# A change to a kernel

A Trainium2 kernel in raw Bass. Each change is traced through the code before it is run; then its result is given, and at the end why.

## The inputs

From the reference program:

~~~python
D_MODEL = 1024
BATCH = 1
SEQ = 512
DEPTH = 2
CHUNK = 64
D_CONV = D_MODEL // 4
CONV_WIDTH = 31
SB_HEAD_DIM = 64
D_SB = D_MODEL // 2
N_SB_HEADS = D_SB // SB_HEAD_DIM
RET_HEAD_DIM = 64
D_RET = D_MODEL // 4
N_RET_HEADS = D_RET // RET_HEAD_DIM
D_MIX = D_CONV + D_SB + D_RET
D_IN_PROJ = 2 * D_CONV + 3 * D_SB + 4 * D_RET
D_FF = ((8 * D_MODEL // 3 + 127) // 128) * 128
Q_BLOCK = 128
ROPE_BASE = 10000.0
EPS = 1e-6
DEPTH_2 = 1
MLA_WIDTH = D_MODEL // 2
MLA_V_DIM = 64
MLA_HEADS = MLA_WIDTH // MLA_V_DIM
MLA_QK_NOPE = 64
MLA_QK_ROPE = 32
MLA_Q_RANK = D_MODEL // 4
MLA_KV_RANK = D_MODEL // 8
ROPE_THETA = 10000.0
GDN_WIDTH = D_MODEL // 4
GDN_HEAD_DIM = 64
GDN_HEADS = GDN_WIDTH // GDN_HEAD_DIM
GDN_CONV = 4
POOL_WIDTH = D_MODEL - MLA_WIDTH - GDN_WIDTH
POOL_WINDOWS = (2, 4, 8, 16)
POOL_GROUPS = 4
POOL_GROUP_DIM = POOL_WIDTH // POOL_GROUPS
MIX_WIDTH = MLA_WIDTH + GDN_WIDTH + POOL_WIDTH
IN_PROJ_DIM = sum(IN_SIZES)
N_GROUPS = 4
EXPERTS_PER_GROUP = 8
def setup_inputs(seed=0):
    out = dict(first_inputs(seed))
    for name, value in second_inputs(seed + 1).items():
        if name != "x":
            out[name + "_2"] = value
    return out
def setup_inputs(seed=0):
    import zlib
    import numpy as np
    out = dict(_drawn_inputs(seed))
    spreads = {}
    factors = {'ffn1_norm': 2.707,
     'conv_ln_g': 4.112,
     'conv_ln_b': 4.161,
     'ret_norm_g': 4.755,
     'ffn2_norm': 3.888,
     'mla_q_norm_2': 8.0,
     'mla_kv_norm_2': 6.815,
     'gdn_out_norm_2': 17.42,
     'pool_scale_2': 9.701,
     'router_b_group_2': 26.716,
     'router_b_expert_2': 6.724}
    for name, (base, spread) in spreads.items():
        noise = np.random.default_rng([zlib.crc32(name.encode()), seed]).standard_normal(out[name].shape)
        drawn = base * np.exp(spread * noise) if base else spread * noise
        out[name] = __import__('jax').numpy.asarray(drawn.astype(out[name].dtype))
    for name, factor in factors.items():
        out[name] = (out[name] * factor).astype(out[name].dtype)
    return out
~~~

## The kernel

This version passes the check below. Parts that the changes do not touch are left out, as marked.

~~~python
from contextlib import ExitStack
import concourse.bass as bass
import numpy as np
from concourse import mybir
F32 = mybir.dt.float32
U32 = mybir.dt.uint32
ACT = mybir.ActivationFunctionType
ALU = mybir.AluOpType
AXX = mybir.AxisListType.X
P = 128
T = 512
D = 1024
KD = D // P
NT = T // P
DEPTH = 2
FF = 2816
KF = FF // P
CW = 256
SLOT = KD * CW
NSLOT = 5
HEAD = 64
CHUNK = 64
SB_HEADS = 8
RET_HEADS = 4
CONV_TAPS = 31
PAD = CONV_TAPS - 1
MLA_HEADS = 8
NOPE, ROPE = 64, 32
QK = NOPE + ROPE
GDN_HEADS = 4
GDN_TAPS = 4
POOL_WINDOWS = (2, 4, 8, 16)
EXPERTS = 32
GROUPS = 4
PER_GROUP = EXPERTS // GROUPS
ALPHA = 2 ** 0.25
RMS_EPS, LN_EPS = 1e-6, 1e-5
BIG = 1e30
def constant_tables():
    i = np.arange(P)
    row, col = i[:, None], i[None, :]
    same64 = (row // 64) == (col // 64)
    t = {}
    t["ident"] = np.eye(P)
    t["ones"] = np.ones((P, P))
    t["sum64"] = same64 * 1.0
    t["mean64"] = same64 / 64.0
    t["centre64"] = np.eye(P) - same64 / 64.0
    t["neg_suffix"] = -1.0 * (row >= col)
    t["neg_ones"] = -np.ones((P, P))
    t["swap64"] = np.where(same64, np.where(row == col + 32, -1.0 * (col % 64 < 32), 0.0)
                           + np.where(row == col - 32, 1.0 * (col % 64 >= 32), 0.0), 0.0)
    r, c = row - NOPE, col - NOPE
    inside = (r >= 0) & (r < ROPE) & (c >= 0) & (c < ROPE)
    t["swap32"] = np.where(inside, np.where(r == c + 16, -1.0 * (c < 16), 0.0)
# ... lines 56 to 59 left out
    for lv in range(6):
        s = 2 ** lv
        t[f"level{lv}"] = 1.0 * (((col // s) % 2 == 1) & (row // s == col // s - 1))
    pos = np.arange(T, dtype=np.float32)
    inv = (1.0 / (np.float32(10000.0) ** (np.arange(32, dtype=np.float32) / np.float32(32)))).astype(np.float32)
    ang = (pos[None, :] * inv[i % 32][:, None]).astype(np.float32)
    t["cos64"], t["sin64"] = np.cos(ang.astype(np.float64)), np.sin(ang.astype(np.float64))
    inv = (np.float32(10000.0) ** (-np.arange(0, 32, 2, dtype=np.float32) / np.float32(32))).astype(np.float32)
    ang = (pos[None, :] * inv[i % 16][:, None]).astype(np.float32)
    t["cos32"], t["sin32"] = np.cos(ang.astype(np.float64)), np.sin(ang.astype(np.float64))
    tt = np.arange(T)[None, :]
    for h in range(RET_HEADS):
        gamma = 1.0 - 2.0 ** (-5.0 - h)
        t[f"decay{h}"] = np.where(tt // CHUNK >= row // CHUNK, gamma ** np.abs(tt - row), 0.0) * HEAD ** -0.5
    for g in range(2):
        win = np.array([POOL_WINDOWS[2 * g + (p >= 64)] for p in range(P)])[:, None]
        t[f"inv_count{g}"] = 1.0 / np.minimum(tt + 1, win)
    t["rms_eps"] = np.full((P, 1), RMS_EPS)
    t["ln_eps"] = np.full((P, 1), LN_EPS)
    t["one"] = np.ones((P, 1))
    t["expert_id"] = np.tile(np.arange(EXPERTS)[None, :], (P, 1))
    t["pad"] = np.full((P, 4), -BIG)
    return {k: np.asarray(v, np.float32) for k, v in t.items()}
def offsets(widths):
    at, out = 0, {}
    for name, w in widths:
        out[name] = (at, at + w)
        at += w
    return out, at
CONSTS = constant_tables()
CONST_AT, CONST_W = offsets([(k, v.shape[1]) for k, v in CONSTS.items()])
PARAM_AT, PARAM_W = offsets([
    ("ffn1_norm", DEPTH * KD), ("mix_norm", DEPTH * KD), ("ffn2_norm", DEPTH * KD), ("final_norm", KD),
    ("conv_w", DEPTH * 2 * CONV_TAPS), ("conv_b", DEPTH * 2), ("conv_ln_g", DEPTH * 2),
    ("conv_ln_b", DEPTH * 2), ("ret_norm_g", DEPTH * 2),
    ("c", KD), ("b_mod", 6 * KD), ("q_norm", 2), ("kv_norm", 1), ("gdn_conv", 6 * GDN_TAPS),
    ("gdn_g", 1), ("pool_scale", 2), ("pool_w", 128), ("router_w", KD * (GROUPS + EXPERTS)),
    ("ln1_g", KD), ("ln1_b", KD), ("ln2_g", KD), ("ln2_b", KD)])
ROW_AT, ROW_W = offsets([("dt_bias", GDN_HEADS), ("a_log", GDN_HEADS), ("router_b", GROUPS + EXPERTS)])
class Queue:
    def __init__(self, sem):
        self.sem, self.count, self.steps, self.reached = sem, 0, [], {}
    def wait(self, *marks):
        for sem, value in marks:
            if value > self.reached.get(id(sem), 0):
                self.reached[id(sem)] = value
                self.steps.append(lambda e, s=sem, v=value: e.wait_ge(s, v))
    def do(self, op, *marks):
        self.wait(*marks)
        self.count += 1
        self.steps.append(lambda e: op(e).then_inc(self.sem, 1))
        return self.sem, self.count
    def quiet(self, op, *marks):
        self.wait(*marks)
        self.steps.append(op)
    @property
    def last(self):
        return (self.sem, self.count)
class Buffer:
    def __init__(self, ap):
        self.ap, self.free = ap, ()
    def release(self, *marks):
        self.free = marks
class Rotation:
    def __init__(self, aps):
        self.buffers, self.n = [Buffer(a) for a in aps], 0
    def take(self):
        b = self.buffers[self.n % len(self.buffers)]
        self.n += 1
        assert b.free is not None, "taken before its readers are queued"
        out = Buffer(b.ap)
        out.free, b.free = b.free, None
        out.release = lambda *marks, b=b: setattr_free(b, marks)
        return out
def setattr_free(b, marks):
    b.free = marks
def build(nc, io, stages=None):
    with ExitStack() as ctx:
        def sbuf(name, shape, dt=F32):
            return ctx.enter_context(nc.sbuf_tensor(name, shape, dt))
        def sem(name):
            return ctx.enter_context(nc.semaphore(name))
        x = sbuf("x", [P, KD, T])
        h = sbuf("h", [P, KD, T])
        ring = sbuf("ring", [P, NSLOT, SLOT])
        arena = sbuf("arena", [P, 48 * T])
# ... lines 146 to 148 left out
        small = sbuf("small", [P, 512])
        psum = ctx.enter_context(nc.psum_tensor("psum", [P, 8, T], F32))
        V, A, PE, G = (Queue(sem(f"{n}_done")) for n in ("vector", "scalar", "tensor", "gpsimd"))
        S = Queue(sem("sync_unused"))
        slot_full = [sem(f"slot{i}_full") for i in range(NSLOT)]
        s_const, s_x, s_out = sem("const_loaded"), sem("x_loaded"), sem("out_stored")
        def tile(i, n=1):
            return arena[:, i * T:(i + n) * T]
        def K(name, a=0, b=None):
            lo, hi = CONST_AT[name]
            return const[:, lo + a:(hi if b is None else lo + b)]
        def W(name, a=0, b=None):
            lo, hi = PARAM_AT[name]
            return param[:, lo + a:(hi if b is None else lo + b)]
        banks = Rotation([psum[:, i, :] for i in range(8)])
        def mm(out, lhsT, rhs, start, stop, *marks, last=False, loose=False):
            def op(e):
                return e.matmul(out, lhsT, rhs, start=start, stop=stop, skip_group_check=loose)
            return PE.do(op, *marks) if last else PE.quiet(op, *marks)
        def act(out, in_, func, *marks, scale=1.0, bias=0.0, accum=None):
            if accum is not None:
                return A.do(lambda e: e.activation(out, in_, func, bias=bias, scale=scale, accum_out=accum), *marks)
            return A.do(lambda e: e.activation(out, in_, func, bias=bias, scale=scale), *marks)
        def tt(out, a, b, op, *marks, q=V):
            return q.do(lambda e: e.tensor_tensor(out, a, b, op), *marks)
        def ts(out, a, s1, s2, op0, op1, *marks, q=V):
            if op1 is None:
                return q.do(lambda e: e.tensor_scalar(out, a, s1, None, op0), *marks)
            return q.do(lambda e: e.tensor_scalar(out, a, s1, s2, op0, op1), *marks)
        def stt(out, a, s, b, op0, op1, *marks):
            return V.do(lambda e: e.scalar_tensor_tensor(out=out, in0=a, scalar=s, in1=b, op0=op0, op1=op1), *marks)
        def copy(out, a, *marks, q=V):
            if q is A:
                return act(out, a, ACT.Copy, *marks)
            return q.do(lambda e: e.tensor_copy(out, a), *marks)
        def fence():
            marks = [q.last for q in (V, A, PE, G) if q.count]
            for q in (V, A, PE, G):
                q.wait(*[m for m in marks])
        loads = [0]
        slot_free = [()] * NSLOT
        def load(src, width=SLOT):
            i = loads[0] % NSLOT
            use = loads[0] // NSLOT + 1
            loads[0] += 1
            assert slot_free[i] is not None, "slot filled before its readers are queued"
            S.wait(*slot_free[i])
            slot_free[i] = None
            S.steps.append(lambda e: e.dma_start(ring[:, i, 0:width], src).then_inc(slot_full[i], 16))
            return i, (slot_full[i], 16 * use)
        def done_with(i, *marks):
            slot_free[i] = marks
        def inv_root(out, ss, n, eps, *marks):
            m = act(out, ss, ACT.Ln, *marks, scale=1.0 / n, bias=K(eps)[0:out.shape[0]])
            return act(out, out, ACT.Exp, m, scale=-0.5)
        def sigmoid_of(buf, src, *marks):
            return act(buf, src, ACT.Sigmoid, *marks)
        def silu_of(buf, src, *marks):
            return act(buf, src, ACT.Silu, *marks)
        S.steps.append(lambda e: e.dma_start(const[:, :], io["consts"]).then_inc(s_const, 16))
        S.steps.append(lambda e: e.dma_start(param[:, :], io["params"]).then_inc(s_const, 16))
        S.steps.append(lambda e: e.dma_start(rowp[:, :], io["rows"]).then_inc(s_const, 16))
        S.steps.append(lambda e: e.dma_start(x[:, :, :], io["xT"].rearrange("(t p) n -> p t n", p=P)).then_inc(s_x, 16))
        for q in (V, A, PE, G):
            q.wait((s_const, 48), (s_x, 16))
        temps = Rotation([tile(i) for i in range(40, 48)])
        sums = Rotation([sbuf(f"square_sum{i}", [P, T])[:, :] for i in range(2)])
        class SquareSum:
            def __init__(self, n, stat="ones"):
                self.n, self.k, self.stat = n, 0, stat
                self.acc = temps.take() if n == 1 else sums.take()
            def add(self, src, *marks):
                self.k += 1
                if self.k == 1:
# ... lines 223 to 228 left out
            def flush(self):
# ... lines 230 to 232 left out
                self.acc.release(self.mark)
        def rms_to_h(stats, gain, at):
            stats.flush()
            r = temps.take()
# ... lines 237 to 241 left out
            return marks
        def project(out, kt_n, lhs, rhs, *marks, rhs_marks=None):
            for kt in range(kt_n):
                extra = (rhs_marks[kt],) if rhs_marks else ()
                m = mm(out, lhs(kt), rhs(kt), kt == 0, kt == kt_n - 1, *(marks if kt == 0 else ()), *extra,
                       last=kt == kt_n - 1)
            return m
# ... lines 249 to 257 left out
        def mod_step(j, ready):
# ... lines 259 to 263 left out
            done_with(i, m)
            mod_waiting.append((j, acc, m))
        def mod_columns():
            if not mod_waiting:
                return
            b = banks.take()
            for at, (j, acc, m) in enumerate(mod_waiting):
                for n in range(2):
                    mark = mm(b.ap[:, 2 * at + n:2 * at + n + 1], acc.ap[:, n * P:(n + 1) * P], K("one"), True, True, m,
                              *b.free, last=True)
                acc.release(mark)
            j0, n = mod_waiting[0][0], len(mod_waiting)
            m = tt(mod[:, 2 * j0:2 * (j0 + n)], b.ap[:, 0:2 * n], W("b_mod", 2 * j0, 2 * (j0 + n)), ALU.add, mark)
            b.release(m)
            mod_waiting.clear()
            mod_marks.append(m)
        def ffn(h_ready, w_in, w_out, stats, aside=None):
            hid_ready = []
            for j in range(FF // CW):
# ... lines 283 to 303 left out
            for j in range(D // CW):
                bb = [banks.take(), banks.take()]
                for k0 in range(0, KF, KD):
# ... lines 307 to 320 left out
                    done_with(i, m)
        def mixer1(layer, h_ready, stats):
            w_in, w_out = io["mix_w_in"][layer], io["mix_w_out"][layer]
            gate_b, q_sb, k_sb, v_sb, q_r, k_r, v_r, g_r, acc = 20, 0, 4, 8, 12, 14, 16, 18, 20
# ... lines 325 to 343 left out
            def keep(dst, q=A, scale=1.0):
                def take(n, b, m):
                    if scale == 1.0:
                        mk = copy(tile(dst + n), b.ap, m, q=q)
                    else:
                        mk = act(tile(dst + n), b.ap, ACT.Copy, m, scale=scale)
                    b.release(mk)
                    ready[dst + n] = mk
                return take
# ... lines 353 to 370 left out
                def keep_v(t, b, m, j=j):
                    mk = copy(tile(v_sb + t)[:, j * CW:(j + 1) * CW], b.ap[:, 0:CW], m, q=A)
                    b.release(mk)
                    ready["v_sb", t, j] = mk
                proj_N(6 + j, keep_v)
            def rotate(dst):
                def take(n, b, m):
                    plain = temps.take()
                    mp = copy(plain.ap, b.ap, m, *plain.free, q=A)
                    b.release(mp)
                    sw = banks.take()
                    ms = mm(sw.ap, K("swap64"), plain.ap, True, True, mp, *sw.free, last=True)
                    m1 = tt(tile(dst + n), plain.ap, K("cos64"), ALU.mult, mp)
                    turned = temps.take()
                    m2 = tt(turned.ap, sw.ap, K("sin64"), ALU.mult, ms, *turned.free)
                    sw.release(m2)
                    plain.release(m1, ms)
                    m3 = tt(tile(dst + n), tile(dst + n), turned.ap, ALU.add, m1, m2)
                    turned.release(m3)
                    ready[dst + n] = m3
# ... lines 391 to 393 left out
            def keep_vr(t, b, m):
                mk = copy(arena[:, v_r * T + t * CW:v_r * T + (t + 1) * CW], b.ap[:, 0:CW], m, q=A)
                b.release(mk)
                ready["v_r", t] = mk
# ... lines 398 to 414 left out
            def conv_some(n):
                for _ in range(n):
                    next(conv, None)
# ... lines 418 to 421 left out
            def head_rows(i):
                return slice(HEAD * (i % 2), HEAD * (i % 2) + HEAD)
# ... lines 424 to 431 left out
            def sb_scores(i):
# ... lines 433 to 449 left out
                return bb, sp, before_only(sp.ap, ms), ms
            def sb_mix(i, bb, sp, sp_ready, z_read):
                rows = head_rows(i)
                w = turns[2].take()
# ... lines 454 to 516 left out
                    m = mm(mean.ap, K("ones"), tile(acc + n), n == 0, n == 1, ready["conv", n], *mean.free, last=True)
# ... lines 518 to 574 left out
        def residual(d, b, m, stats):
            mx = tt(x[:, d, :], b.ap, x[:, d, :], ALU.add, m)
            b.release(mx)
            stats.add(x[:, d, :], mx)
        def out_project(w_out, y_ready, take, stats):
            for j in range(D // CW):
                i, full = load(w_out[j])
# ... lines 582 to 587 left out
        def mixer2(h_ready):
# ... lines 589 to 591 left out
            PP = 16
# ... lines 593 to 599 left out
            m_pads = (V.do(lambda e: e.memset(gpad[:, :, 0:GDN_TAPS - 1], 0.0)),
                      V.do(lambda e: e.memset(ppad[:, :, 0:PP], 0.0)))
            def proj(i, full, n, m_rows, take, at=None, rows=None):
                b = banks.take()
                c0 = n * P if at is None else at
# ... lines 605 to 609 left out
            def keep(dst, name, q=A):
                def take(n, b, m):
                    mk = copy(dst(n), b.ap, m, *m_pads, q=q)
                    b.release(mk)
                    ready[name, n] = mk
                return take
# ... lines 616 to 622 left out
            def keep_kr(n, b, m):
                mk = copy(kr.ap[NOPE:QK, :], b.ap[NOPE:QK, :], m, *kr.free, q=A)
                b.release(mk)
                ready["kr"] = mk
# ... lines 627 to 813 left out
            def cols(a):
                return small[:, a:a + 16]
# ... lines 816 to 842 left out
            AT, QKT, TT, UU, XX = 38, 42, 6, 20, 10
            BT = (24, 25, 26, 14)
# ... lines 845 to 888 left out
            for lv in range(6):
                for hd in range(GDN_HEADS):
                    B_, X_ = tile(BT[hd]), tile(XX + hd)
                    T_, U_ = tile(TT + hd), tile(UU + hd)
# ... lines 893 to 932 left out
                                      s=tile(src + f)[:, t * P:(t + 1) * P]: e.transpose(o, s, K("ident")), *b.free)
# ... lines 934 to 1029 left out
        def layer_norm(marks, gain, shift):
            mean = banks.take()
            for k in range(KD):
                m = mm(mean.ap, K("ones"), x[:, k, :], k == 0, k == KD - 1, marks[k], *mean.free, last=True)
            mu = Buffer(tile(39))
            m = act(mu.ap, mean.ap, ACT.Copy, m, V.last, scale=-1.0 / D)
            mean.release(m)
            var = SquareSum(KD)
            for k in range(KD):
                mc_ = tt(x[:, k, :], x[:, k, :], mu.ap, ALU.add, m)
                var.add(x[:, k, :], mc_)
            var.flush()
            r = temps.take()
            m = inv_root(r.ap, var.bank.ap, D, "ln_eps", var.mark, *r.free)
            var.bank.release(m)
            out = []
            for k in range(KD):
                m1 = stt(x[:, k, :], x[:, k, :], W(gain, k, k + 1), r.ap, ALU.mult, ALU.mult, m)
                out.append(ts(x[:, k, :], x[:, k, :], W(shift, k, k + 1), None, ALU.add, None, m1))
            r.release(out[-1])
            return out
        def modulate(x_ready, which):
            sh, sc = which * 3 * KD, which * 3 * KD + KD
            return [ts(h[:, k, :], x[:, k, :], mod[:, sc + k:sc + k + 1], mod[:, sh + k:sh + k + 1], ALU.mult, ALU.add,
                       x_ready[k], PE.last) for k in range(KD)]
        def gated(d, src, which, m, release=None):
            gt = which * 3 * KD + 2 * KD + d
            s = temps.take()
            m = ts(s.ap, src, mod[:, gt:gt + 1], None, ALU.mult, None, m, *s.free)
            if release:
                release(m)
            m = stt(x[:, d, :], x[:, d, :], ALPHA, s.ap, ALU.mult, ALU.add, m)
            s.release(m)
            return m
        def moe(h_ready):
            y = lambda d: tile(d)
            wsel = tile(8)
            nat = small[:, 320:448]
            m_rows = None
            for t in range(NT):
                b = banks.take()
                for k in range(KD):
                    mm(b.ap[:, 0:36], h[:, k, t * P:(t + 1) * P], W("router_w", 36 * k, 36 * k + 36), k == 0, False,
                       h_ready[k], *b.free)
                m = mm(b.ap[:, 0:36], K("ones")[0:1, :], rowp[0:1, 8:44], False, True, last=True)
                g8, top, e_ = nat[:, 0:8], nat[:, 8:16], nat[:, 16:24]
                m1 = copy(g8[:, 0:4], b.ap[:, 0:4], m)
                m1 = copy(g8[:, 4:8], K("pad"), m1)
                m1 = V.do(lambda e: e.max(top, g8), m1)
                idx = small[:, 448:456].bitcast(U32)
                m1 = V.do(lambda e: e.max_index(idx, top, g8), m1)
                gi, gp, ng = nat[:, 24:25], nat[:, 25:26], nat[:, 26:27]
                m1 = copy(gi, idx[:, 0:1], m1)
                m1 = ts(ng, top[:, 0:1], -1.0, None, ALU.mult, None, m1)
                m1 = act(e_[:, 0:4], g8[:, 0:4], ACT.Exp, m1, bias=ng, accum=gp)
                m1 = V.do(lambda e: e.reciprocal(gp, gp), m1)
                lg, keep_ = nat[:, 32:64], nat[:, 64:96]
                m1 = ts(nat[:, 27:28], gi, float(PER_GROUP), None, ALU.mult, None, m1)
                m1 = ts(keep_, K("expert_id"), nat[:, 27:28], None, ALU.subtract, None, m1)
                m1 = ts(lg, keep_, 0.0, None, ALU.is_ge, None, m1)
                m1 = ts(keep_, keep_, float(PER_GROUP), None, ALU.is_lt, None, m1)
                m1 = tt(keep_, keep_, lg, ALU.mult, m1)
                m1 = ts(lg, keep_, 1.0, BIG, ALU.subtract, ALU.mult, m1)
                m1 = tt(keep_, keep_, b.ap[:, 4:36], ALU.mult, m1)
                b.release(m1)
                m1 = tt(lg, lg, keep_, ALU.add, m1)
                m1 = V.do(lambda e: e.max(top, lg), m1)
                m1 = V.do(lambda e: e.max_index(idx, top, lg), m1)
                i2, d2 = nat[:, 28:30], nat[:, 30:31]
                m1 = copy(i2, idx[:, 0:2], m1)
                m1 = tt(d2, top[:, 1:2], top[:, 0:1], ALU.subtract, m1)
                m1 = act(d2, d2, ACT.Exp, m1)
                w1, w2 = nat[:, 96:97], nat[:, 97:98]
                m1 = ts(w1, d2, 1.0, None, ALU.add, None, m1)
                m1 = V.do(lambda e: e.reciprocal(w1, w1), m1)
                m1 = tt(w1, w1, gp, ALU.mult, m1)
                m1 = tt(w2, w1, d2, ALU.mult, m1)
                m1 = ts(lg, K("expert_id"), i2[:, 0:1], w1, ALU.is_equal, ALU.mult, m1)
                m1 = ts(keep_, K("expert_id"), i2[:, 1:2], w2, ALU.is_equal, ALU.mult, m1)
                m1 = tt(lg, lg, keep_, ALU.add, m1)
                b = banks.take()
                m = PE.do(lambda e, b=b: e.transpose(b.ap[0:EXPERTS, 0:P], lg, K("ident")), m1, *b.free)
                m_rows = copy(wsel[0:EXPERTS, t * P:(t + 1) * P], b.ap[0:EXPERTS, 0:P], m)
                b.release(m_rows)
                V.wait(m_rows)
            sel_t = Rotation([tile(9)[0:EXPERTS, i * P:(i + 1) * P] for i in range(4)])
            actt = Rotation([tile(10 + i) for i in range(6)])
            y_ready = [None] * KD
            held = None
            def down(e, slots, hid):
                i, full = slots
                for d in range(KD):
                    b = banks.take()
                    for k in range(2):
                        m = mm(b.ap, ring[:, i, k * D + d * P:k * D + (d + 1) * P], hid[k][0].ap, k == 0, k == 1, full,
                               hid[k][1], *b.free, last=True)
                    if e == 0:
                        y_ready[d] = copy(y(d), b.ap, m)
                    else:
                        y_ready[d] = tt(y(d), b.ap, y(d), ALU.add, m, y_ready[d])
                    b.release(y_ready[d])
                for k in range(2):
                    hid[k][0].release(m)
                done_with(i, m)
            for e in range(EXPERTS):
                ig, fg = load(io["moe_gate"][e])
                iu, fu = load(io["moe_up"][e])
                s = sel_t.take()
                m = ts(s.ap, K("ones")[0:EXPERTS, :], K("ident")[0:EXPERTS, e:e + 1], None, ALU.mult, None, *s.free, q=G)
                wb = banks.take()
                m = mm(wb.ap, s.ap, wsel[0:EXPERTS, :], True, True, m, m_rows, *wb.free, last=True)
                s.release(m)
                wbs = temps.take()
                m_w = copy(wbs.ap, wb.ap, m, *wbs.free, q=A)
                wb.release(m_w)
                hid = []
                for n in range(2):
                    bg, bu = banks.take(), banks.take()
                    mg = project(bg.ap, KD, lambda k: ring[:, ig, k * CW + n * P:k * CW + n * P + P],
                                 lambda k: h[:, k, :], fg, *bg.free)
                    mu = project(bu.ap, KD, lambda k: ring[:, iu, k * CW + n * P:k * CW + n * P + P],
                                 lambda k: h[:, k, :], fu, *bu.free)
                    s, a_ = temps.take(), actt.take()
                    m = silu_of(s.ap, bg.ap, mg, *s.free)
                    bg.release(m)
                    m = tt(s.ap, bu.ap, s.ap, ALU.mult, m, mu)
                    bu.release(m)
                    m = tt(a_.ap, s.ap, wbs.ap, ALU.mult, m, m_w, *a_.free, q=G)
                    s.release(m)
                    hid.append((a_, m))
                wbs.release(m)
                done_with(ig, mg)
                done_with(iu, mu)
                if held:
                    down(*held)
                held = (e, load(io["moe_down"][e]), hid)
            down(*held)
            return y_ready
        def run():
            stats = SquareSum(KD)
            for k in range(KD):
                stats.add(x[:, k, :])
            c_ready = mod_start()
            for layer in range(DEPTH):
                hr = rms_to_h(stats, "ffn1_norm", layer * KD)
                stats = SquareSum(KD)
                aside = None
                if layer == 0:
                    def aside(j):
                        mod_columns()
                        for n in range(24 * j // 11, 24 * (j + 1) // 11):
                            mod_step(n, c_ready)
                ffn(hr, io["ffn1_in"][layer], io["ffn1_out"][layer], stats, aside)
                if layer == 0:
                    mod_columns()
# ... lines 1185 to 1210 left out
            hr = modulate(xr, 0)
            V.wait(hr[-1])
            nonlocal_temps(45, 48)
            y_ready = mixer2(hr)
            fence()
            nonlocal_temps(40, 48)
            if stage("mixed"):
                for k in range(KD):
                    copy(x[:, k, :], h[:, k, :])
                return
            xr = [None] * KD
            def take(d, b, m):
                xr[d] = gated(d, b.ap, 0, m, b.release)
            out_project(io["w_out2"], y_ready, take, None)
            xr = layer_norm(xr, "ln1_g", "ln1_b")
            if stage("ln1"):
                return
            hr = modulate(xr, 1)
            fence()
            ym = moe(hr)
            xr = [gated(d, tile(d), 1, ym[d]) for d in range(KD)]
            layer_norm(xr, "ln2_g", "ln2_b")
        def nonlocal_temps(a, b):
            temps.buffers, temps.n = [Buffer(tile(i)) for i in range(a, b)], 0
        seen = {}
        mod_marks = []
        def stage(name):
            seen[name] = seen.get(name, 0) + 1
            return stages == f"{name}.{seen[name]}"
        run()
        S.wait(V.last)
        S.steps.append(lambda e: e.dma_start(io["outT"].rearrange("(t p) n -> p t n", p=P), x[:, :, :]).then_inc(s_out, 16))
        S.wait((s_out, 16))
        block = ctx.enter_context(nc.Block())
        @block.sync
        def _(e):
            for s in S.steps:
                s(e)
        @block.scalar
        def _(e):
            for s in A.steps:
                s(e)
        @block.vector
        def _(e):
            for s in V.steps:
                s(e)
        @block.gpsimd
        def _(e):
            for s in G.steps:
                s(e)
        @block.tensor
        def _(e):
            for s in PE.steps:
                s(e)
def column_chunks(w):
    *lead, k, n = w.shape
    w = w.reshape(*lead, k // P, P, n // CW, CW)
    w = np.moveaxis(w, -2, -4)
    return np.ascontiguousarray(np.swapaxes(w, -3, -2)).reshape(*lead, n // CW, P, k // P * CW)
def feature_columns(v):
    v = np.asarray(v)
    return v.reshape(-1, P).T
def pack(i):
    a = {k: np.asarray(v) for k, v in i.items()}
    w2 = a["w_in_2"][0]
    perm = np.concatenate([np.arange(0, 384), np.arange(320, 416), np.arange(1440, 1448), np.arange(0, 24),
                           np.arange(416, 1440), np.arange(1448, 1704)])
    params = {
        "ffn1_norm": feature_columns(a["ffn1_norm"]), "mix_norm": feature_columns(a["mix_norm"]),
        "ffn2_norm": feature_columns(a["ffn2_norm"]), "final_norm": feature_columns(a["final_norm"]),
        "conv_w": a["conv_w"].reshape(DEPTH, CONV_TAPS, 2, P).transpose(3, 0, 2, 1).reshape(P, -1),
        "conv_b": feature_columns(a["conv_b"]), "conv_ln_g": feature_columns(a["conv_ln_g"]),
        "conv_ln_b": feature_columns(a["conv_ln_b"]), "ret_norm_g": feature_columns(a["ret_norm_g"]),
        "c": feature_columns(a["c_2"]), "b_mod": feature_columns(a["b_mod_2"]),
        "q_norm": feature_columns(a["mla_q_norm_2"]), "kv_norm": feature_columns(a["mla_kv_norm_2"]),
        "gdn_conv": a["gdn_conv_2"][0].reshape(GDN_TAPS, 6, P).transpose(2, 1, 0).reshape(P, -1),
        "gdn_g": np.concatenate([a["gdn_out_norm_2"][0]] * 2)[:, None],
        "pool_scale": feature_columns(a["pool_scale_2"]),
        "pool_w": a["pool_w_2"][0].reshape(2, 2, 64, 64).transpose(1, 2, 0, 3).reshape(P, 128),
        "router_w": np.concatenate([a["router_w_group_2"][0], a["router_w_expert_2"][0]], 1)
        .reshape(KD, P, 36).transpose(1, 0, 2).reshape(P, -1),
        "ln1_g": feature_columns(a["ln1_g_2"]), "ln1_b": feature_columns(a["ln1_b_2"]),
        "ln2_g": feature_columns(a["ln2_g_2"]), "ln2_b": feature_columns(a["ln2_b_2"]),
    }
    return {
        "xT": np.ascontiguousarray(a["x"][0].T),
        "consts": np.concatenate(list(CONSTS.values()), 1),
        "params": np.ascontiguousarray(np.concatenate([params[k] for k in PARAM_AT], 1)),
        "rows": np.concatenate([a["gdn_dt_bias_2"][0], a["gdn_a_log_2"][0], a["router_b_group_2"][0],
                                a["router_b_expert_2"][0]])[None, :],
        "ffn1_in": column_chunks(a["ffn1_w_in"]), "ffn1_out": column_chunks(a["ffn1_w_out"]),
        "mix_w_in": column_chunks(a["mix_w_in"]), "mix_w_out": column_chunks(a["mix_w_out"]),
        "ffn2_in": column_chunks(a["ffn2_w_in"]), "ffn2_out": column_chunks(a["ffn2_w_out"]),
        "w_mod": column_chunks(a["w_mod_2"][0]),
        "w_in2": column_chunks(w2[:, perm]),
        "w_uq": np.ascontiguousarray(a["mla_w_uq_2"][0].reshape(2, P, MLA_HEADS * QK).transpose(1, 0, 2)).reshape(P, -1),
        "w_ukv": np.ascontiguousarray(a["mla_w_ukv_2"][0]),
        "w_out2": column_chunks(a["w_out_2"][0]),
        "moe_gate": column_chunks(a["moe_w_gate_2"][0])[:, 0],
        "moe_up": column_chunks(a["moe_w_up_2"][0])[:, 0],
        "moe_down": np.ascontiguousarray(a["moe_w_down_2"][0].reshape(EXPERTS, 2, P, D).transpose(0, 2, 1, 3))
        .reshape(EXPERTS, P, 2 * D),
    }
def kernel(**inputs):
    import concourse.bacc as bacc
    from concourse.bass_utils import run_bass_kernel_spmd
    nc = bacc.Bacc("TRN2", target_bir_lowering=False, num_devices=1)
    arrays = pack(inputs)
    io = {k: nc.dram_tensor(k, v.shape, mybir.dt.from_np(v.dtype), kind="ExternalInput").ap() for k, v in arrays.items()}
    io["outT"] = nc.dram_tensor("outT", (D, T), F32, kind="ExternalOutput").ap()
    build(nc, io)
    r = run_bass_kernel_spmd(nc, [arrays], core_ids=[0])
    return np.ascontiguousarray(np.asarray(r.results[0]["outT"]).T)[None]
~~~

## The check

Each version is built for the chip and then run in the instruction-level simulator with its race detector on. The run must end, and the outputs must be finite and agree with the reference within bounds. A version can fail by a data race, a semaphore race, a deadlock, NaN or inf, wrong values, a read of memory that it has not written, or a refusal by the build. The simulator fills memory that was never written with NaN and refuses most reads of bytes that still belong to an earlier tile. The race detector takes semaphore waits and drains, with what follows from them, as order. Queue order serves between TensorE's matmuls and transposes, except in the row-tile case below; on another engine it does not order a compute instruction's write after an earlier compute instruction's read, whatever the distance. It also counts as data races, when nothing orders them, two engines on one PSUM bank and 32-partition quadrant, reads included; two matmuls from different row tiles of one tiling mode into one bank and quadrant; and two Pool instructions in which different Q7 cores both read or both write the same 16 partitions, the cores being counted from each operand's start partition. A wait on an engine's compute instruction covers its earlier compute instructions. Most reads of SBUF or PSUM bytes last written under another tensor's name are refused, padding included.

## Change 1, to the kernel above

~~~diff
--- before.py
+++ after.py
@@ -31,6 +31,7 @@
 GDN_TAPS = 4
 POOL_WINDOWS = (2, 4, 8, 16)
 EXPERTS = 32
+NBLOCK = EXPERTS + (2 * T - EXPERTS) // P
 GROUPS = 4
 PER_GROUP = EXPERTS // GROUPS
 ALPHA = 2 ** 0.25
@@ -78,6 +79,8 @@
     t["ln_eps"] = np.full((P, 1), LN_EPS)
     t["one"] = np.ones((P, 1))
     t["expert_id"] = np.tile(np.arange(EXPERTS)[None, :], (P, 1))
+    t["before"] = 1.0 * (row < col)
+    t["token_id"] = i[:, None] + P * np.arange(NT)[None, :]
     t["pad"] = np.full((P, 4), -BIG)
     return {k: np.asarray(v, np.float32) for k, v in t.items()}
 def offsets(widths):
@@ -96,6 +99,7 @@
     ("gdn_g", 1), ("pool_scale", 2), ("pool_w", 128), ("router_w", KD * (GROUPS + EXPERTS)),
     ("ln1_g", KD), ("ln1_b", KD), ("ln2_g", KD), ("ln2_b", KD)])
 ROW_AT, ROW_W = offsets([("dt_bias", GDN_HEADS), ("a_log", GDN_HEADS), ("router_b", GROUPS + EXPERTS)])
+SCRATCH = {"h_rows": (T, D), "slot_token": (NBLOCK * P, 1), "block_rows": (NBLOCK * P, D)}
 class Queue:
     def __init__(self, sem):
         self.sem, self.count, self.steps, self.reached = sem, 0, [], {}
@@ -1061,11 +1065,9 @@
             m = stt(x[:, d, :], x[:, d, :], ALPHA, s.ap, ALU.mult, ALU.add, m)
             s.release(m)
             return m
-        def moe(h_ready):
-            y = lambda d: tile(d)
-            wsel = tile(8)
+        def route(h_ready):
             nat = small[:, 320:448]
-            m_rows = None
+            ids, wts = small[:, 96:104], small[:, 104:112]
             for t in range(NT):
                 b = banks.take()
                 for k in range(KD):
@@ -1081,8 +1083,8 @@
                 gi, gp, ng = nat[:, 24:25], nat[:, 25:26], nat[:, 26:27]
                 m1 = copy(gi, idx[:, 0:1], m1)
                 m1 = ts(ng, top[:, 0:1], -1.0, None, ALU.mult, None, m1)
-                m1 = act(e_[:, 0:4], g8[:, 0:4], ACT.Exp, m1, bias=ng, accum=gp)
-                m1 = V.do(lambda e: e.reciprocal(gp, gp), m1)
+                ma = act(e_[:, 0:4], g8[:, 0:4], ACT.Exp, m1, bias=ng, accum=gp)
+                m_gp = V.do(lambda e: e.reciprocal(gp, gp), ma)
                 lg, keep_ = nat[:, 32:64], nat[:, 64:96]
                 m1 = ts(nat[:, 27:28], gi, float(PER_GROUP), None, ALU.mult, None, m1)
                 m1 = ts(keep_, K("expert_id"), nat[:, 27:28], None, ALU.subtract, None, m1)
@@ -1095,76 +1097,222 @@
                 m1 = tt(lg, lg, keep_, ALU.add, m1)
                 m1 = V.do(lambda e: e.max(top, lg), m1)
                 m1 = V.do(lambda e: e.max_index(idx, top, lg), m1)
-                i2, d2 = nat[:, 28:30], nat[:, 30:31]
-                m1 = copy(i2, idx[:, 0:2], m1)
+                m1 = copy(ids[:, 2 * t:2 * t + 2], idx[:, 0:2], m1)
+                d2 = nat[:, 30:31]
                 m1 = tt(d2, top[:, 1:2], top[:, 0:1], ALU.subtract, m1)
                 m1 = act(d2, d2, ACT.Exp, m1)
-                w1, w2 = nat[:, 96:97], nat[:, 97:98]
+                w1, w2 = wts[:, 2 * t:2 * t + 1], wts[:, 2 * t + 1:2 * t + 2]
                 m1 = ts(w1, d2, 1.0, None, ALU.add, None, m1)
-                m1 = V.do(lambda e: e.reciprocal(w1, w1), m1)
-                m1 = tt(w1, w1, gp, ALU.mult, m1)
+                m1 = V.do(lambda e, w1=w1: e.reciprocal(w1, w1), m1)
+                m1 = tt(w1, w1, gp, ALU.mult, m1, m_gp)
                 m1 = tt(w2, w1, d2, ALU.mult, m1)
-                m1 = ts(lg, K("expert_id"), i2[:, 0:1], w1, ALU.is_equal, ALU.mult, m1)
-                m1 = ts(keep_, K("expert_id"), i2[:, 1:2], w2, ALU.is_equal, ALU.mult, m1)
-                m1 = tt(lg, lg, keep_, ALU.add, m1)
+            return ids, wts, m1
+        def moe(h_ready):
+            def at(first, n):
+                return arena[:, first * T:first * T + n]
+            s_rows, s_init, s_scatter, s_back = (sem(n) for n in ("h_rows", "slots_cleared", "slots_scattered", "slots_read"))
+            rows_buf = [at(0, D), at(2, D), at(4, D), at(6, D)]
+            for t in range(NT):
+                for half in range(2):
+                    b = banks.take()
+                    for k in range(4):
+                        d = 4 * half + k
+                        m = PE.do(lambda e, o=b.ap[:, k * P:(k + 1) * P], i_=h[:, d, t * P:(t + 1) * P]:
+                                  e.transpose(o, i_, K("ident")), h_ready[d], *b.free)
+                    m = copy(rows_buf[t][:, half * T:(half + 1) * T], b.ap, m, q=(A, V)[half])
+                    b.release(m)
+                    if half == 0:
+                        m0 = m
+                S.wait(m0, m)
+                S.steps.append(lambda e, t=t: e.dma_start(io["h_rows"][t * P:(t + 1) * P, :], rows_buf[t]).then_inc(s_rows, 16))
+            ids, wts, m_route = route(h_ready)
+            picks = at(8, 2 * NT * EXPERTS)
+            both = at(9, NT * EXPERTS)
+            prod = at(10, 2 * NT * EXPERTS)
+            run, total = at(11, EXPERTS), arena[:, 11 * T + 64:11 * T + 64 + EXPERTS]
+            first = arena[:, 11 * T + 128:11 * T + 128 + EXPERTS]
+            for c in range(2 * NT):
+                m = ts(picks[:, c * EXPERTS:(c + 1) * EXPERTS], K("expert_id"), ids[:, c:c + 1], None, ALU.is_equal, None, m_route)
+            for t in range(NT):
+                m = tt(both[:, t * EXPERTS:(t + 1) * EXPERTS], picks[:, 2 * t * EXPERTS:(2 * t + 1) * EXPERTS],
+                       picks[:, (2 * t + 1) * EXPERTS:(2 * t + 2) * EXPERTS], ALU.add, m)
+            rank = banks.take()
+            for t in range(NT):
+                o = rank.ap[:, t * EXPERTS:(t + 1) * EXPERTS]
+                for u in range(t + 1):
+                    mr = mm(o, K("before") if u == t else K("ones"), both[:, u * EXPERTS:(u + 1) * EXPERTS], u == 0,
+                            u == t, m, *rank.free, last=True)
+            count = banks.take()
+            for t in range(NT):
+                mc = mm(count.ap[:, 0:EXPERTS], K("ones"), both[:, t * EXPERTS:(t + 1) * EXPERTS], t == 0, t == NT - 1,
+                        *count.free, last=True)
+            m = ts(total, count.ap[:, 0:EXPERTS], 0.0, None, ALU.is_gt, None, mc)
+            for lim in (128.0, 256.0, 384.0):
+                m = ts(run, count.ap[:, 0:EXPERTS], lim, None, ALU.is_gt, None, m)
+                m = tt(total, total, run, ALU.add, m)
+            count.release(m)
+            m = V.do(lambda e: e.tensor_tensor_scan(run, K("ones")[:, 0:EXPERTS], total, 0.0, ALU.mult, ALU.add), m)
+            m = tt(first, run, total, ALU.subtract, m)
+            m_first = ts(first, first, float(P), None, ALU.mult, None, m)
+            ends = at(12, NBLOCK * EXPERTS)
+            for blk in range(NBLOCK):
+                m = ts(ends[:, blk * EXPERTS:(blk + 1) * EXPERTS], run, float(blk), None, ALU.is_le, None, m_first)
+            bexp = small[:, 128:128 + NBLOCK]
+            m = V.do(lambda e: e.tensor_reduce(bexp, ends.rearrange("p (b n) -> p b n", n=EXPERTS), AXX, ALU.add), m)
+            bexp_u = small[:, 168:168 + NBLOCK].bitcast(U32)
+            m_blk = ts(bexp_u, bexp, float(EXPERTS - 1), None, ALU.min, None, m)
+            dest, dest_u = small[:, 112:120], small[:, 120:128].bitcast(U32)
+            for t in range(NT):
+                r_ = rank.ap[:, t * EXPERTS:(t + 1) * EXPERTS]
+                m = tt(both[:, t * EXPERTS:(t + 1) * EXPERTS], r_, first, ALU.add, mr, mc, m_first)
+                for k in range(2):
+                    c = 2 * t + k
+                    sl = slice(c * EXPERTS, (c + 1) * EXPERTS)
+                    m1 = tt(prod[:, sl], picks[:, sl], both[:, t * EXPERTS:(t + 1) * EXPERTS], ALU.mult, m)
+            rank.release(m)
+            m = V.do(lambda e: e.tensor_reduce(dest, prod.rearrange("p (c n) -> p c n", n=EXPERTS), AXX, ALU.add), m1)
+            m_dest = copy(dest_u, dest, m)
+            zero = at(15, P)
+            mz = G.do(lambda e: e.memset(zero[0:NBLOCK, :], 0.0))
+            G.wait(mz)
+            slots = io["slot_token"]
+            G.steps.append(lambda e: e.dma_start(slots.rearrange("(b p) o -> b (p o)", p=P), zero[0:NBLOCK, :]).then_inc(s_init, 16))
+            G.wait((s_init, 16), m_dest)
+            for c in range(2 * NT):
+                G.steps.append(lambda e, c=c: e.indirect_dma_start(
+                    out=slots, out_offset=bass.IndirectOffsetOnAxis(ap=dest_u[:, c:c + 1], axis=0),
+                    in_=K("token_id")[:, c // 2:c // 2 + 1], in_offset=None).then_inc(s_scatter, 16))
+            G.wait((s_scatter, 16 * 2 * NT))
+            tok_rows = at(16, P)
+            G.steps.append(lambda e: e.dma_start(tok_rows[0:NBLOCK, :], slots.rearrange("(b p) o -> b (p o)", p=P)).then_inc(s_back, 16))
+            b = banks.take()
+            m = PE.do(lambda e: e.transpose(b.ap[:, 0:NBLOCK], tok_rows[0:NBLOCK, :], K("ident")[0:NBLOCK, 0:NBLOCK]),
+                      (s_back, 16), *b.free)
+            tok_u = small[:, 208:208 + NBLOCK].bitcast(U32)
+            m_tok = copy(tok_u, b.ap[:, 0:NBLOCK], m)
+            b.release(m_tok)
+            NG = 3
+            gathered = [at(17 + 2 * i, D) for i in range(NG)]
+            s_gather = [sem(f"gathered{i}") for i in range(NG)]
+            gather_free = [()] * NG
+            turned = Rotation([at(23 + 2 * i, D) for i in range(2)])
+            hid = Rotation([at(27, CW), arena[:, 27 * T + CW:28 * T]])
+            hid_t = Rotation([at(28, CW), arena[:, 28 * T + CW:29 * T]])
+            outs = Rotation([at(29 + 2 * i, D) for i in range(3)])
+            s_y = sem("block_rows_stored")
+            G.wait((s_rows, 16 * NT), m_tok)
+            def gather(blk):
+                i = blk % NG
+                G.wait(*gather_free[i])
+                G.steps.append(lambda e: e.indirect_dma_start(
+                    out=gathered[i], out_offset=None, in_=io["h_rows"],
+                    in_offset=bass.IndirectOffsetOnAxis(ap=tok_u[:, blk:blk + 1], axis=0)).then_inc(s_gather[i], 16))
+                return i, (s_gather[i], 16 * (blk // NG + 1))
+            def turn(blk, g):
+                i, full = g
+                x_t = turned.take()
+                marks = []
+                for half in range(2):
+                    b = banks.take()
+                    for k in range(4):
+                        m = PE.do(lambda e, o=b.ap[:, k * P:(k + 1) * P], s=gathered[i][:, (4 * half + k) * P:(4 * half + k + 1) * P]:
+                                  e.transpose(o, s, K("ident")), full, *b.free)
+                    mk = copy(x_t.ap[:, half * T:(half + 1) * T], b.ap, m, *x_t.free, q=(A, V)[half])
+                    b.release(mk)
+                    marks.append(mk)
+                gather_free[i] = (m,)
+                return x_t, marks
+            expert_of = {}
+            def expert_load(name, blk, half, marks=()):
+                def src(e):
+                    if blk not in expert_of:
+                        expert_of[blk] = e.value_load(bexp_u[0:1, blk:blk + 1], min_val=0, max_val=EXPERTS - 1)
+                    w = io[name][bass.DynSlice(expert_of[blk], 1)]
+                    w = w.rearrange("a p c -> (a p) c")
+                    return w if half is None else w[:, half * SLOT:(half + 1) * SLOT]
+                return load_with(src)
+            def load_with(src):
+                i = loads[0] % NSLOT
+                use = loads[0] // NSLOT + 1
+                loads[0] += 1
+                S.wait(*slot_free[i])
+                slot_free[i] = None
+                S.steps.append(lambda e: e.dma_start(ring[:, i, :], src(e)).then_inc(slot_full[i], 16))
+                return i, (slot_full[i], 16 * use)
+            def gate_up(blk, x_t, x_marks):
                 b = banks.take()
-                m = PE.do(lambda e, b=b: e.transpose(b.ap[0:EXPERTS, 0:P], lg, K("ident")), m1, *b.free)
-                m_rows = copy(wsel[0:EXPERTS, t * P:(t + 1) * P], b.ap[0:EXPERTS, 0:P], m)
-                b.release(m_rows)
-                V.wait(m_rows)
-            sel_t = Rotation([tile(9)[0:EXPERTS, i * P:(i + 1) * P] for i in range(4)])
-            actt = Rotation([tile(10 + i) for i in range(6)])
-            y_ready = [None] * KD
-            held = None
-            def down(e, slots, hid):
-                i, full = slots
-                for d in range(KD):
+                for half in range(2):
+                    i, full = expert_load("moe_in", blk, half)
+                    for k in range(4):
+                        m = mm(b.ap, x_t.ap[:, (4 * half + k) * P:(4 * half + k + 1) * P], ring[:, i, k * T:(k + 1) * T],
+                               half + k == 0, half == 1 and k == 3, full, x_marks[half], *b.free, last=k == 3)
+                    done_with(i, m)
+                x_t.release(m)
+                hb = hid.take()
+                m = silu_of(hb.ap, b.ap[:, 0:CW], m, *hb.free)
+                m = tt(hb.ap, hb.ap, b.ap[:, CW:2 * CW], ALU.mult, m)
+                b.release(m)
+                return hb, m
+            def turn_hidden(hb, m):
+                b, ht = banks.take(), hid_t.take()
+                for k in range(2):
+                    mk = PE.do(lambda e, o=b.ap[:, k * P:(k + 1) * P], s=hb.ap[:, k * P:(k + 1) * P]:
+                               e.transpose(o, s, K("ident")), m, *b.free)
+                hb.release(mk)
+                mk = copy(ht.ap, b.ap[:, 0:CW], mk, *ht.free)
+                b.release(mk)
+                return ht, mk
+            def down(blk, ht, m_ht):
+                i, full = expert_load("moe_down", blk, None)
+                ob = outs.take()
+                marks = []
+                for half in range(2):
                     b = banks.take()
                     for k in range(2):
-                        m = mm(b.ap, ring[:, i, k * D + d * P:k * D + (d + 1) * P], hid[k][0].ap, k == 0, k == 1, full,
-                               hid[k][1], *b.free, last=True)
-                    if e == 0:
-                        y_ready[d] = copy(y(d), b.ap, m)
-                    else:
-                        y_ready[d] = tt(y(d), b.ap, y(d), ALU.add, m, y_ready[d])
-                    b.release(y_ready[d])
-                for k in range(2):
-                    hid[k][0].release(m)
+                        m = mm(b.ap, ht.ap[:, k * P:(k + 1) * P], ring[:, i, k * D + half * T:k * D + (half + 1) * T], k == 0,
+                               k == 1, full, m_ht, *b.free, last=True)
+                    mk = copy(ob.ap[:, half * T:(half + 1) * T], b.ap, m, *ob.free, q=(A, V)[half])
+                    b.release(mk)
+                    marks.append(mk)
+                ht.release(m)
                 done_with(i, m)
-            for e in range(EXPERTS):
-                ig, fg = load(io["moe_gate"][e])
-                iu, fu = load(io["moe_up"][e])
-                s = sel_t.take()
-                m = ts(s.ap, K("ones")[0:EXPERTS, :], K("ident")[0:EXPERTS, e:e + 1], None, ALU.mult, None, *s.free, q=G)
-                wb = banks.take()
-                m = mm(wb.ap, s.ap, wsel[0:EXPERTS, :], True, True, m, m_rows, *wb.free, last=True)
-                s.release(m)
-                wbs = temps.take()
-                m_w = copy(wbs.ap, wb.ap, m, *wbs.free, q=A)
-                wb.release(m_w)
-                hid = []
-                for n in range(2):
-                    bg, bu = banks.take(), banks.take()
-                    mg = project(bg.ap, KD, lambda k: ring[:, ig, k * CW + n * P:k * CW + n * P + P],
-                                 lambda k: h[:, k, :], fg, *bg.free)
-                    mu = project(bu.ap, KD, lambda k: ring[:, iu, k * CW + n * P:k * CW + n * P + P],
-                                 lambda k: h[:, k, :], fu, *bu.free)
-                    s, a_ = temps.take(), actt.take()
-                    m = silu_of(s.ap, bg.ap, mg, *s.free)
-                    bg.release(m)
-                    m = tt(s.ap, bu.ap, s.ap, ALU.mult, m, mu)
-                    bu.release(m)
-                    m = tt(a_.ap, s.ap, wbs.ap, ALU.mult, m, m_w, *a_.free, q=G)
-                    s.release(m)
-                    hid.append((a_, m))
-                wbs.release(m)
-                done_with(ig, mg)
-                done_with(iu, mu)
+                n_out[0] += 1
+                A.wait(*marks)
+                A.steps.append(lambda e: e.dma_start(io["block_rows"][blk * P:(blk + 1) * P, :], ob.ap).then_inc(s_y, 16))
+                ob.release((s_y, 16 * n_out[0]))
+            n_out = [0]
+            S.wait(m_blk)
+            g = [gather(0), gather(1)]
+            cur = turn(0, g[0])
+            held = None
+            for blk in range(NBLOCK):
+                if blk + 2 < NBLOCK:
+                    g.append(gather(blk + 2))
+                hb, m = gate_up(blk, *cur)
+                if blk + 1 < NBLOCK:
+                    cur = turn(blk + 1, g[blk + 1])
                 if held:
                     down(*held)
-                held = (e, load(io["moe_down"][e]), hid)
+                held = (blk, *turn_hidden(hb, m))
             down(*held)
-            return y_ready
+            fence()
+            G.wait((s_y, 16 * NBLOCK))
+            pair = [[at(4 * t + 2 * k, D) for k in range(2)] for t in range(NT)]
+            s_pair = [[sem(f"pair{t}{k}") for k in range(2)] for t in range(NT)]
+            for t in range(NT):
+                for k in range(2):
+                    c = 2 * t + k
+                    G.steps.append(lambda e, t=t, k=k, c=c: e.indirect_dma_start(
+                        out=pair[t][k], out_offset=None, in_=io["block_rows"],
+                        in_offset=bass.IndirectOffsetOnAxis(ap=dest_u[:, c:c + 1], axis=0)).then_inc(s_pair[t][k], 16))
+            bb = [banks.take() for _ in range(KD)]
+            for t in range(NT):
+                m = ts(pair[t][0], pair[t][0], wts[:, 2 * t:2 * t + 1], None, ALU.mult, None, (s_pair[t][0], 16))
+                m = stt(pair[t][0], pair[t][1], wts[:, 2 * t + 1:2 * t + 2], pair[t][0], ALU.mult, ALU.add, m, (s_pair[t][1], 16))
+                for d in range(KD):
+                    mt = PE.do(lambda e, o=bb[d].ap[:, t * P:(t + 1) * P], s=pair[t][0][:, d * P:(d + 1) * P]:
+                               e.transpose(o, s, K("ident")), m, *bb[d].free)
+            return bb, mt
         def run():
             stats = SquareSum(KD)
             for k in range(KD):
@@ -1227,8 +1375,8 @@
                 return
             hr = modulate(xr, 1)
             fence()
-            ym = moe(hr)
-            xr = [gated(d, tile(d), 1, ym[d]) for d in range(KD)]
+            bb, m = moe(hr)
+            xr = [gated(d, bb[d].ap, 1, m, bb[d].release) for d in range(KD)]
             layer_norm(xr, "ln2_g", "ln2_b")
         def nonlocal_temps(a, b):
             temps.buffers, temps.n = [Buffer(tile(i)) for i in range(a, b)], 0
@@ -1306,8 +1454,8 @@
         "w_uq": np.ascontiguousarray(a["mla_w_uq_2"][0].reshape(2, P, MLA_HEADS * QK).transpose(1, 0, 2)).reshape(P, -1),
         "w_ukv": np.ascontiguousarray(a["mla_w_ukv_2"][0]),
         "w_out2": column_chunks(a["w_out_2"][0]),
-        "moe_gate": column_chunks(a["moe_w_gate_2"][0])[:, 0],
-        "moe_up": column_chunks(a["moe_w_up_2"][0])[:, 0],
+        "moe_in": np.ascontiguousarray(np.stack([a["moe_w_gate_2"][0], a["moe_w_up_2"][0]], 2)
+                                       .reshape(EXPERTS, KD, P, 2 * CW).transpose(0, 2, 1, 3)).reshape(EXPERTS, P, -1),
         "moe_down": np.ascontiguousarray(a["moe_w_down_2"][0].reshape(EXPERTS, 2, P, D).transpose(0, 2, 1, 3))
         .reshape(EXPERTS, P, 2 * D),
     }
@@ -1317,6 +1465,8 @@
     nc = bacc.Bacc("TRN2", target_bir_lowering=False, num_devices=1)
     arrays = pack(inputs)
     io = {k: nc.dram_tensor(k, v.shape, mybir.dt.from_np(v.dtype), kind="ExternalInput").ap() for k, v in arrays.items()}
+    for name, shape in SCRATCH.items():
+        io[name] = nc.dram_tensor(name, shape, F32, kind="Internal").ap()
     io["outT"] = nc.dram_tensor("outT", (D, T), F32, kind="ExternalOutput").ap()
     build(nc, io)
     r = run_bass_kernel_spmd(nc, [arrays], core_ids=[0])
~~~

### Trace

1. The diff in order.
- Constants: `NBLOCK` = 32 + (1024-32)//128 = 39; tables `before` and `token_id`.
- `SCRATCH`: DRAM tensors `h_rows`, `slot_token`, `block_rows`.
- `route` replaces the routing loop and keeps `ids` (small 96..103) and `wts` (104..111). The `V.wait(m_rows)` and the per-tile transpose go.
- `moe`: rows of h to DRAM (`s_rows`); ranks and counts in two banks; `slot_token` cleared, scattered, read back (`s_init`, `s_scatter`, `s_back`); gathers (`s_gather`, 3 buffers); register-indexed weight loads into `ring`; three `outs` buffers stored from the scalar queue under `s_y`; final gathers under `s_pair`.
- `run`: `gated` now reads eight banks. `pack` and `kernel`: `moe_in`, Internal tensors.

2. Routing without `V.wait(m_rows)`. Can t=1 overwrite `g8` while t=0 is reading it? ACT's Exp reads `g8`, and the vector queue waits on `ma` for the `m_gp` reciprocal. Vector reads of `g8` are covered because each later `m1` wait covers earlier vector instructions. Only the last `w2` multiply can still be open at the next `copy(g8...)`, and it touches `wts` and `d2`. The new `ts(nat[:, 27:28], gi, ...)` skips `m_gp`, but `w1*gp` waits on it. `w1` is bound in its lambda. Closed by these waits.

3. Rows of h. Each t takes two banks; transposes read `h[:, d, ...]` after `h_ready[d]`. ACT copies half 0 and VectorE half 1 from different banks. `S.wait(m0, m)` covers both before the store. The four stores share `s_rows`, and the only wait is for 64, the full total, so no subset can meet it.

4. Ranks. `before` is 1 for row<col, so `lhsT.T @ rhs` is a strict prefix over tokens. For t=0 there is one matmul; for t=3, u=0..2 use `ones` and u=3 uses `before`, start at u=0, stop at u=3. Does the start at t=1 destroy t=0's sum in the bank? The Trainium skill's PSUM page says the first matmul's flag clears bits, not data, and t=0's group is already finished. Both columns 32t..32t+31 are disjoint. Closed.

5. Block counts. A count of 129 gives 1+1 = 2 blocks; 512 gives 4. The sum is at most 39. The scan gives inclusive ends; `first` = (run-total)*128; the number of ends <= blk is the expert, clamped to 31. `run` is rewritten only after the preceding `tt` is waited for. `both` is overwritten only after `mr, mc`, which cover TensorE's reads of it. Destinations are unique.

6. Space. `ends` needs 39*32 = 1248 columns in tiles 12..14; `zero` is 15, `tok_rows` 16, gathers 17..22, turned 23..26, hid 27, hid_t 28, outs 29..34; temps start at 40. In `small`, bexp 128..166, bexp_u 168..206, tok_u 208..246, nat from 320. No overlap. Const growth is 132 columns, small.

7. Token table. `mz` is waited for before the clearing DMA, `s_init` 16 before the scatters, and `s_scatter` 128 is the total of eight. `tok_rows` is read after `s_back` 16. Is the unbound `b` in that transpose lambda rebound later? Later takes are inside nested functions or named `bb`, so it is not. Slots not scattered hold 0, a valid token.

8. Gathers. Block 0, 1, 2 use buffers 0, 1, 2; gather(3) is queued after turn(0) set `gather_free[0]`. That PE mark lies behind a wait on `s_gather[0]` >= 16, so one increment is complete before the next starts. Each semaphore has one DMA in flight. The last trip, 38, uses buffer 2 with value 16*13. Sound.

9. Weights. `S.wait(m_blk)` precedes `value_load`. Block 0 loads ring slots 0 and 1, block 1 loads 2 and 3, down(0) loads 4; each `done_with` follows its readers. `moe_in` has 8*512 = 4096 columns, two halves of SLOT = 2048; column k*512 is gate then up, matching `b.ap[:, 0:CW]` and `CW:2*CW`. ACT reads the bank before VectorE, ordered by m. Whether the dynamic slice rearranges cleanly rests on the builder.

10. Output stores. `ob.release((s_y, 16 * n_out[0]))`, with `outs` a rotation of three and one semaphore.
- down(0): buffer 0, no wait, store 1 issued, mark 16.
- down(1): buffer 1, store 2, mark 32. down(2): buffer 2, store 3, mark 48.
- down(3): buffer 0 again, so ACT and VectorE wait `s_y >= 16` before overwriting it.

Does anything make store 1 finish before stores 2 and 3 raise the count? Before each store stands only `A.wait(*marks)`, copies by ACT and VectorE; none of these waits on `s_y` in the first three trips. Three stores can be in flight with up to 48 increments. The Trainium skill's DMA page says each participating engine posts its own +1, completion is not FIFO per issuing engine, and two DMAs in flight on one semaphore let a wait of 16(k+1) pass before DMA k has landed. So 16 can be met by, say, 8 from store 1, 4 from store 2 and 4 from store 3.

Does the weight path impose an order? TensorE work of block 3 depends on gathers, ring loads and banks, none of which wait on `s_y`. The middle trip, down(20), waits 16*18 with stores 18, 19 and 20 possibly outstanding; the last, down(38), waits 16*36. The fault stands on each.

11. Tail. `fence()` and `G.wait((s_y, 16*39))` wait for everything, so the final gathers are ordered. Pair buffers cover tiles 0..15, whose users have ended. Each `s_pair` has one DMA. Eight banks are all released before `bb`; `gated` waits on `mt`, which covers earlier transposes.

12. Weighing. Everything traced closes except step 10: partial totals of `s_y` can be met by increments of different stores. It follows from the queued waits, not from timing, and the overwrite of `ob` behind it is the data race that would result. The semaphore fault is the direct one and is met at the first such wait, in down(3). The remaining doubt is the builder's handling of the dynamic slice and of indirect writes. The forecast is a semaphore race.

Verdict before the run: it fails with a semaphore race (chance of passing: 9 in 100).

### Result

The version failed with a semaphore race.

~~~text
SemaphoreRace: Activation (I-2731) waits for semaphore $120 block_rows_stored >= 16, which can be met by Activation (I-2706) (incremented it to 16) and also by Activation (I-2724) (incremented it to 48): on hardware the wait may pass after either.
~~~

## Trying a fix

Step 10 found this fault. The wait for `block_rows_stored` >= 16 in I-2731 is the reuse of buffer 0 in down(3); I-2706 (to 16) and I-2724 (to 48) are stores 1 and 3 on the one `s_y`. Each `outs` buffer needs its own semaphore.

~~~diff
--- before.py
+++ after.py
@@ -1200,5 +1200,5 @@
             hid_t = Rotation([at(28, CW), arena[:, 28 * T + CW:29 * T]])
             outs = Rotation([at(29 + 2 * i, D) for i in range(3)])
-            s_y = sem("block_rows_stored")
+            s_y = [sem(f"block_rows_stored{i}") for i in range(3)]
             G.wait((s_rows, 16 * NT), m_tok)
             def gather(blk):
@@ -1277,8 +1277,9 @@
                 ht.release(m)
                 done_with(i, m)
+                stored, use = s_y[n_out[0] % 3], n_out[0] // 3 + 1
                 n_out[0] += 1
                 A.wait(*marks)
-                A.steps.append(lambda e: e.dma_start(io["block_rows"][blk * P:(blk + 1) * P, :], ob.ap).then_inc(s_y, 16))
-                ob.release((s_y, 16 * n_out[0]))
+                A.steps.append(lambda e: e.dma_start(io["block_rows"][blk * P:(blk + 1) * P, :], ob.ap).then_inc(stored, 16))
+                ob.release((stored, 16 * use))
             n_out = [0]
             S.wait(m_blk)
@@ -1297,5 +1298,5 @@
             down(*held)
             fence()
-            G.wait((s_y, 16 * NBLOCK))
+            G.wait(*[(s, 16 * len(range(i, NBLOCK, 3))) for i, s in enumerate(s_y)])
             pair = [[at(4 * t + 2 * k, D) for k in range(2)] for t in range(NT)]
             s_pair = [[sem(f"pair{t}{k}") for k in range(2)] for t in range(NT)]
~~~

`outs` and `s_y` now turn together, so store 4 on the first semaphore is issued only after copies that waited for its 16. Each semaphore has one store in flight. Thirty-nine stores give 13 per semaphore, and the final gathers wait for 208 on all three. Two more semaphores are needed, which is small. The remaining risk lies behind the first stop: the later dynamic loads, the indirect gathers from `block_rows` and the output values have not yet been shown to pass. Chance of passing: 86 in 100.

The patched version passed the check.

The run confirms that with one semaphore per `outs` buffer the build, the race detector and the values pass; the patched version was not run on a chip. The patch cures the fault and adds no order beyond each buffer's reuse, so three stores may still be in flight. It gives up nothing of the change but two more semaphores. `s_rows` and `s_scatter` are shared too, but are waited for only at their full totals, so they need no mending.

## Why change 1 failed

The deciding rule is in the message and on the Trainium skill's DMA page: a wait for part of a shared count names no particular DMA while a later one, ordered neither after the wait nor after the DMAs it counts, may be in flight. `A.wait(*marks)` orders copies before a store, not one store before another. Before the change the loop kept its sums in `y(d)` and stored nothing to DRAM, so it had no such count.

A chip could go wrong: the copies could overwrite `ob` while it is still being stored, putting wrong rows in `block_rows`; not run.

The trace in hindsight. Step 10 decided it, and its counts hold: `down(20)` waits 16*18 and `down(38)` waits 16*36. The doubts left in steps 9 and 12, the dynamic slice of the weights and the indirect writes, were left to the builder. The patched version keeps those lines and passes the check, which settles them for the build and the simulator. The trace named no second fault, and the run showed none.

To carry over. When a change stores from several rotating buffers, check whether their DMAs share a semaphore and whether any wait asks for a partial total while later stores may be in flight. Such a wait is safe only if every DMA beyond its count is ordered after the wait, or after the completion of the DMAs that it counts. One DMA at a time on each semaphore is a simple way to get this.
